# A change to a kernel

A Trainium2 kernel in Tile. Each change is traced through the code before it is run; then its result is given, and at the end why.

## The inputs

From the reference program:

~~~python
D_MODEL = 1024
BATCH = 1
SEQ = 1024
DEPTH = 2
GRID_W = 64
CTX_LEN = 256
HEAD_DIM = 64
Q_BLOCK = 128
WINDOW = 128
ROPE_THETA = 10000.0
EPS = 1e-6
NEG_INF = -1e30
A_Q_HEADS = 8
A_KV_HEADS = 2
A_GROUP = A_Q_HEADS // A_KV_HEADS
B_HEADS = 8
B_Q_RANK = 256
B_KV_RANK = 128
B_NOPE = 64
B_ROPE = 32
B_V = 64
C_Q_HEADS = 8
C_KV_HEADS = 2
C_GROUP = C_Q_HEADS // C_KV_HEADS
D_HEADS = 4
D_V = 2 * HEAD_DIM
EVEN_SIZES = (A_Q_HEADS * HEAD_DIM, A_KV_HEADS * HEAD_DIM, A_KV_HEADS * HEAD_DIM, B_Q_RANK, B_KV_RANK, B_ROPE)
ODD_SIZES = (C_Q_HEADS * HEAD_DIM, C_KV_HEADS * HEAD_DIM, C_KV_HEADS * HEAD_DIM,
             D_HEADS * 2 * HEAD_DIM, D_HEADS * 2 * HEAD_DIM, D_HEADS * D_V)
EVEN_IN = sum(EVEN_SIZES)
ODD_IN = sum(ODD_SIZES)
MIX_WIDTH = A_Q_HEADS * HEAD_DIM + B_HEADS * B_V
FFN_HIDDEN = -(-8 * D_MODEL // (3 * 256)) * 256
N_EVEN = (DEPTH + 1) // 2
N_ODD = DEPTH // 2
kernel_name = "hybrid_diffusion_prefix_trunk"
_drawn_inputs = setup_inputs
def setup_inputs(seed: int = 0) -> dict:
    key = jax.random.key(seed)
    ks = jax.random.split(key, 24)
    D = D_MODEL
    def nrm(k, shape, scale):
        return jax.random.normal(k, shape, jnp.float32) * scale
    return {
        "x": nrm(ks[0], (BATCH, SEQ, D), 1.0),
        "c": nrm(ks[1], (BATCH, D), 1.0),
        "ctx": nrm(ks[2], (BATCH, CTX_LEN, D), 1.0),
        "c_ctx": nrm(ks[3], (D,), 1.0),
        "ada_w": nrm(ks[4], (DEPTH, D, 6 * D), 0.5 * D ** -0.5),
        "ada_b": nrm(ks[5], (DEPTH, 6 * D), 0.02),
        "norm_g": 1.0 + nrm(ks[6], (DEPTH, 4, D), 0.1),
        "ffn_w_in": nrm(ks[7], (DEPTH, D, 2 * FFN_HIDDEN), D ** -0.5),
        "ffn_w_out": nrm(ks[8], (DEPTH, FFN_HIDDEN, D), FFN_HIDDEN ** -0.5),
        "ev_w_in": nrm(ks[9], (N_EVEN, D, EVEN_IN), D ** -0.5),
        "ev_sink": nrm(ks[10], (N_EVEN, A_Q_HEADS), 0.5),
        "ev_q_norm": 1.0 + nrm(ks[11], (N_EVEN, B_Q_RANK), 0.1),
        "ev_w_uq": nrm(ks[12], (N_EVEN, B_Q_RANK, B_HEADS * (B_NOPE + B_ROPE)), B_Q_RANK ** -0.5),
        "ev_kv_norm": 1.0 + nrm(ks[13], (N_EVEN, B_KV_RANK), 0.1),
        "ev_w_ukv": nrm(ks[14], (N_EVEN, B_KV_RANK, B_HEADS * (B_NOPE + B_V)), B_KV_RANK ** -0.5),
        "ev_w_out": nrm(ks[15], (N_EVEN, MIX_WIDTH, D), MIX_WIDTH ** -0.5),
        "od_w_in": nrm(ks[16], (N_ODD, D, ODD_IN), D ** -0.5),
        "od_qk_norm": 1.0 + nrm(ks[17], (N_ODD, 2, HEAD_DIM), 0.1),
        "od_lambda": nrm(ks[18], (N_ODD, 4, HEAD_DIM), 0.1),
        "od_subln": 1.0 + nrm(ks[19], (N_ODD, D_V), 0.1),
        "od_w_out": nrm(ks[20], (N_ODD, MIX_WIDTH, D), MIX_WIDTH ** -0.5),
    }
def setup_inputs(seed=0):
    import zlib
    import numpy as np
    out = dict(_drawn_inputs(seed))
    spreads = {}
    factors = {'ev_sink': 8.0, 'ev_q_norm': 6.746, 'od_qk_norm': 8.0, 'od_subln': 4.178}
    for name, (base, spread) in spreads.items():
        noise = np.random.default_rng([zlib.crc32(name.encode()), seed]).standard_normal(out[name].shape)
        drawn = base * np.exp(spread * noise) if base else spread * noise
        out[name] = __import__('jax').numpy.asarray(drawn.astype(out[name].dtype))
    for name, factor in factors.items():
        out[name] = (out[name] * factor).astype(out[name].dtype)
    return out
~~~

## The kernel

This version passes the check below. Parts that the changes do not touch are left out, as marked.

~~~python
import math
from collections import deque
from contextlib import ExitStack
import numpy as np
import concourse.bass as bass
import concourse.tile as tile
from concourse import mybir
F32 = mybir.dt.float32
F32R = mybir.dt.float32r
I32 = mybir.dt.int32
AF = mybir.ActivationFunctionType
ALU = mybir.AluOpType
AX = mybir.AxisListType
P = 128
D = 1024
KT = D // P
SEQ = 1024
CTX = 256
TOK = SEQ + CTX
HID = 2816
NJ = HID // P
EPS = 1e-6
NEG = -1e30
GRID_W = 64
LAM_INIT = 0.8 - 0.6 * math.exp(-0.3)
# ... lines 26 to 35 stand in the diff
WIDE, CAP = 1, 3.0
PPACE, OPACE, GPACE, FPACE, EPACE, DPACE = 0.3, 0.5, 0.6, 0.3, 0.5, 0.0
CHUNKS = {"a": (0, 512), "b": (512, 512), "c": (1024, 256)}
def f32(ap):
    return ap.bitcast(F32)
class FM:
    def __init__(self, pr, n, dt):
        self.n = n
        self.per = 1024 // n
        self.tiles = [pr.T(dt) for _ in range(KT // self.per)]
    def __getitem__(self, kt):
        o = (kt % self.per) * self.n
        return self.tiles[kt // self.per][:, o:o + self.n]
class Prog:
    def __init__(self, ctx, nc, tc, d, out):
        self.nc, self.tc, self.d, self.out = nc, tc, d, out
        self.cp = ctx.enter_context(tc.tile_pool(name="cp", bufs=1))
        self.sp = ctx.enter_context(tc.tile_pool(name="sp", bufs=24))
        self.tp = ctx.enter_context(tc.tile_pool(name="tp", bufs=44))
        self.up = ctx.enter_context(tc.tile_pool(name="up", bufs=13))
        self.pb = ctx.enter_context(tc.tile_pool(name="pb", bufs=8, space=bass.MemoryType.PSUM))
# ... lines 57 to 62 left out
        self.stored = {}
# ... lines 64 to 68 left out
    def T(self, dt=F32):
        return self.tp.tile([P, 1024], dt, tag="T", name=self.nm("T"))
    def U(self, dt=F32):
        return self.up.tile([P, 512], dt, tag="U", name=self.nm("U"))
# ... lines 73 to 75 left out
        return self.pb.tile([P, 512], F32, tag="b", name=self.nm("b"))
    def dram(self, shape, dt=F32R):
        return self.dp.tile(shape, dt, name=self.nm("scr"))
    def load(self, dst, src):
        self.nc.sync.dma_start(dst, src)
    def spill(self, dst, src):
        self.nc.gpsimd.dma_start(dst, src)
    def tick(self, us=2.0, share=1.0, wide=WIDE):
# ... lines 84 to 88 left out
        while self.credit > 0:
# ... lines 90 to 101 left out
    def long(self, g):
        self.seq.append([g, 0.0])
    def until(self, ready):
        while not ready():
            self.tick(2.0, wide=2)
    def drain(self):
        while self.bg or self.seq:
            self.tick()
    def drain_slow(self):
        while self.slow:
            self.run(self.slow.popleft())
    def defer(self, f, after):
        self.late.append([after, f])
    def age(self):
        for e in self.late:
            e[0] -= 1
        while self.late and self.late[0][0] <= 0:
            self.late.popleft()[1]()
    def flush(self):
        while self.late:
            self.late.popleft()[1]()
    @staticmethod
    def run(gen):
        for _ in gen:
            pass
# ... lines 127 to 146 left out
    def mm3(self, ps, terms):
        n = len(terms)
        for i, (wh, wl, xh, xl) in enumerate(terms):
# ... lines 150 to 152 left out
    def wload(self, src):
        raw = self.T()
        self.load(raw, src)
        return raw
    def wsplit(self, raw, w=1024):
        hi, lo = self.T(F32R), self.T(F32R)
        self.split(raw[:, :w], hi[:, :w], lo[:, :w])
        return hi, lo
    def setup(self):
        nc, d = self.nc, self.d
        self.par = self.cp.tile([P, NPAR], F32, name="par")
        self.load(self.par, d["par"])
        self.ident = self.cp.tile([P, P], F32, name="ident")
        self.load(self.ident, d["ident"])
# ... lines 167 to 173 left out
        self.silc = self.cp.tile([P, KT, 32], F32, name="silc")
# ... lines 175 to 179 left out
    def g_ada(self, l, g, ahead=2):
        nc, d = self.nc, self.d
        ws = {}
        def load(kt):
            ws[kt] = [self.T(), self.T()]
            for i in range(2):
                c0 = g * 2048 + i * 1024
                self.load(ws[kt][i], d["ada_w"][l, kt * P:(kt + 1) * P, c0:c0 + 1024])
        for kt in range(ahead):
            load(kt)
            if ahead < KT:
                yield
        yield
        ps = self.b()
        for kt in range(KT):
            if kt + ahead < KT:
                load(kt + ahead)
            for q in range(4):
                self.mm(ps[32 * q:32 * q + 32, :], self.silc[:, kt, :],
                        ws[kt][q // 2][:, (q % 2) * 512:(q % 2) * 512 + 512], kt == 0, kt == KT - 1)
                yield
            del ws[kt]
        sb = self.U()
        nc.scalar.copy(sb, ps)
        yield
# ... lines 205 to 226 left out
    def rstd(self, acc, n, dim, g=1, eng=None):
# ... lines 228 to 232 left out
        for t in range(nt):
            for i, a in enumerate(acc):
# ... lines 235 to 240 left out
        for _ in range(3):
# ... lines 242 to 246 left out
    def expand(self, cols):
        w = cols.shape[1]
        e = self.U()[:, :w * 64]
# ... lines 250 to 259 left out
    def sq_add(self, acc, x, n, k):
# ... lines 261 to 263 left out
        else:
            t = self.U()
            self.nc.scalar.activation(t[:, :n], x, AF.Square)
            self.tt(a[:, :n], a[:, :n], t[:, :n], ALU.add, eng=(self.nc.gpsimd, self.nc.vector)[k % len(acc)])
    def accs(self, w=1):
        return [self.U() for _ in range(w)]
    def sumsq(self, x, n, kts=KT, w=1):
# ... lines 271 to 274 left out
    def g_modnorm(self, x, n, A, Bv, put, acc=None, w=1):
        nc = self.nc
        if acc is None:
            acc = self.sumsq(x, n, w=w)
            yield -n / 512 * SQW / w
        cols = self.rstd(acc, n, D, eng=nc.vector if w > 1 else None)
        yield -RSW / w
# ... lines 282 to 284 left out
        for kt in range(KT + 1):
            if kt < KT:
                t[kt] = self.U()[:, :n]
                self.stt(t[kt], x[kt], A(kt), rb[:, :n])
# ... lines 289 to 291 left out
            if kt % 2:
                yield n / 512 * MNW
        put((hi, lo))
    def g_residual(self, y, acc, src, G, acc2):
# ... lines 296 to 298 left out
        def fetch(i):
            xs.append(self.T())
            rr = i * y.per * P
            self.load(xs[i].rearrange("p (k n) -> p k n", n=n),
                      src[rr:rr + y.per * P, :].rearrange("(k p) n -> p k n", p=P))
        fetch(0)
        yield -RSW
        rb = self.bcast(cols)
        for i in range(len(y.tiles)):
            if i + 1 < len(y.tiles):
                fetch(i + 1)
            for j in range(y.per):
                kt = i * y.per + j
# ... lines 312 to 315 left out
                if kt % 2:
                    yield n / 512 * RDW
# ... lines 318 to 323 left out
    def load_fm(self, src, c):
        n = CHUNKS[c][1]
        x = FM(self, n, F32)
        for i, t in enumerate(x.tiles):
            r = i * x.per * P
            self.load(t.rearrange("p (k n) -> p k n", n=n),
                      src[r:r + x.per * P, :].rearrange("(k p) n -> p k n", p=P))
        return x
    def store_fm(self, dst, x):
        n = x.n
        for i, t in enumerate(x.tiles):
            r = i * x.per * P
            self.later(lambda dst=dst[r:r + x.per * P, :].rearrange("(k p) n -> p k n", p=P),
                       t=t.rearrange("p (k n) -> p k n", n=n): self.nc.scalar.dma_start(dst, t), SFW)
    def rope(self, q, cos, sin, half, rows=P, n=512):
        mask = [(i + half) % (2 * half) + (i // (2 * half)) * 2 * half for i in range(32)]
        s = self.U()
        self.nc.vector.stream_shuffle(s[:rows, :n], q, mask)
# ... lines 342 to 344 left out
    def tabs(self, which, c, rows=P):
        t0, n = CHUNKS[c]
        ct, st = self.tab[which]
        return ct[:rows, t0:t0 + n], st[:rows, t0:t0 + n]
    def later(self, f, ticks=2):
        def g():
            for _ in range(ticks):
                yield
# ... lines 353 to 355 left out
        self.bg.append(g)
    def split_out(self, q, dst, c, r0, eng=None, done=None):
        t0, n = CHUNKS[c]
        rows = q.shape[0]
        t = self.T(F32R).rearrange("p (x n) -> p x n", x=2)[:rows, :, :n]
        self.nc.scalar.copy(t[:, 0], q)
        self.tt(t[:, 1], q, f32(t[:, 0]), ALU.subtract, eng=eng)
        def move():
            (self.nc.gpsimd if done else self.nc.scalar).dma_start(f32(dst[r0:r0 + rows, :, t0:t0 + n]), f32(t))
# ... lines 365 to 370 left out
    def proj(self, wsrc, order, h, evac, ahead=3):
        return Proj(self, wsrc, order, h, evac, ahead)
    def run_jobs(self, jobs):
        jobs = list(jobs)
        pv = deque()
        jobs[0].load()
        exps = []
        def turn(score, work):
            mx = score() if score else None
            todo = [pv.popleft() for _ in range(min(work, len(pv)))]
# ... lines 381 to 384 left out
            for i, (pre, main) in enumerate(todo):
# ... lines 386 to 390 left out
        for job in jobs:
            starts.append(starts[-1] + job.nslots())
        due = deque()
        for k, job in enumerate(jobs[:-1]):
            due.append((starts[k + 1] + jobs[k + 1].npieces() - 1 + job.delay(), job))
        slot = 0
        for idx, job in enumerate(jobs):
            if idx + 1 < len(jobs):
                jobs[idx + 1].load()
            for pieces, ex in job.s_steps():
                n = len(pieces)
                for i, piece in enumerate(pieces):
                    for e in exps[len(exps) * i // n:len(exps) * (i + 1) // n]:
                        e()
                    if due and due[0][0] <= slot:
                        pv.extend(due.popleft()[1].pv_steps())
                    left = max((due[0][0] if due else starts[-1]) - slot, 1)
                    turn(piece, min(2, (len(pv) + left // 2) // left))
                    slot += 1
                    self.tick()
                exps = ex
        owner = jobs[-1]
        for _, j in due:
            pv.extend(j.pv_steps())
        for e in exps:
            e()
        while self.bg:
            self.tick(0)
        pv.extend(owner.pv_steps())
        while pv:
            turn(None, 1)
            self.tick()
        self.flush()
class Proj:
    def __init__(self, pr, wsrc, order, h, evac, ahead):
        self.pr, self.wsrc, self.order, self.h, self.evac, self.ahead = pr, wsrc, order, h, evac, ahead
        self.first = list(dict.fromkeys(i for i, _ in order))
# ... lines 428 to 433 stand in the diff
            self.raws[i] = self.pr.T()
            self.pr.load(self.raws[i][:, :self.wsrc[i].shape[1]], self.wsrc[i])
# ... lines 436 to 442 stand in the diff
        for k in range(self.ahead):
            self.fetch(k)
# ... lines 445 to 465 stand in the diff
            hi, lo = self.h[c]
            ps = pr.b()
            pr.mm3(ps[:m, :n], [(wh[:, q * m:(q + 1) * m], wl[:, q * m:(q + 1) * m], hi[q], lo[q])
                                for q in range(KT)])
            self.evac(i, c, ps[:m, :n])
            if last[i] == k:
                del self.conv[i]
            pr.tick(n / 100, self.pace)
class Job:
    def __init__(self, pr, nq, full, passes, vt, loadf, epi, sinks=(), local=None, neglam=None, rout=None):
        self.pr, self.nq, self.full = pr, nq, full
        self.passes, self.vt, self.loadf, self.epi = passes, vt, loadf, epi
        self.sinks, self.local, self.neglam, self.rout = sinks, local, neglam, rout
    def load(self):
        if self.loadf:
            self.loadf()
    def npieces(self):
        return 2 if self.local is not None else 3 if self.full else 1
    def nslots(self):
# ... lines 485 to 487 left out
    def s_steps(self):
        pr = self.pr
        self.pb = []
        self.pc = pr.T() if self.local is None else None
# ... lines 492 to 502 left out
    def mms(self, si, qi, kind, a, b):
        pr = self.pr
        s = pr.b()[:, :b - a]
        passes = self.passes(si, qi)
        for pi, (lq, rk) in enumerate(passes):
            pr.mm(s, lq, rk(kind, a, b), pi == 0, pi == len(passes) - 1)
        return s
    def scores(self, si, qi):
        pr, nc = self.pr, self.pr.nc
# ... lines 512 to 515 left out
        parts = (("x", 0, 512), ("x", 512, 1024), ("c", 0, 256)) if self.full else (("c", 0, 256),)
        np_ = len(parts)
        own = {}
        def piece(i):
            s = self.mms(si, qi, *parts[i])
            st.append(s)
# ... lines 522 to 531 left out
        def ex(i):
            kind, a, b = parts[i]
            if i == 0:
# ... lines 535 to 540 left out
                if si == 0:
                    own["x"] = pr.T() if self.full else None
                    self.pb.append(own["x"])
                    own["c"] = self.pc[:, qi * 256:(qi + 1) * 256]
                else:
                    own["x"], own["c"] = pr.T(), pr.U()[:, :256]
# ... lines 547 to 549 left out
            if i == np_ - 1:
                st.clear()
# ... lines 552 to 554 left out
    def combine(self, qi, pb1, pc1, s):
        pr, nc = self.pr, self.pr.nc
# ... lines 557 to 562 left out
        pb, pc = self.pb[qi], self.pc[:, qi * 256:(qi + 1) * 256]
        def rest():
# ... lines 565 to 569 left out
        pr.later(rest, 1)
    def sums(self):
        pr, nc = self.pr, self.pr.nc
# ... lines 573 to 587 left out
        src = self.r[:, 4:4 + self.nq]
# ... lines 589 to 591 left out
        self.pr.nc.vector.reciprocal(out=dst, in_=src)
    def s_local(self, qi):
        pr, nc = self.pr, self.pr.nc
# ... lines 595 to 600 left out
        def local():
            s = self.mms(0, qi, "x", lo * P, lo * P + w)
            pb = pr.T()
            self.pb.append(pb)
            return lambda: nc.vector.tensor_tensor_reduce(
                out=pb[:, 256:256 + w], in0=s, in1=pr.mask[:, mc:mc + w], scale=1.0, scalar=-3.0e38,
# ... lines 607 to 627 left out
    def keys(self):
        if self.local is not None:
            ks = []
            for kt in range(8):
                qs = [q for q in range(self.nq) if abs(self.local + q - kt) <= 1]
                if qs:
                    ks.append((kt, qs[0], qs[-1] + 1))
            return ks + [(8, 0, self.nq), (9, 0, self.nq)]
        return [(kt, 0, self.nq) for kt in (range(10) if self.full else (8, 9))]
    def pv_steps(self):
        pr, nc = self.pr, self.pr.nc
# ... lines 639 to 642 left out
        def tr(j):
# ... lines 644 to 648 left out
            hi, lo = pr.U(F32R), pr.U(F32R)
# ... lines 650 to 679 left out
                pv(j - lag)
            if j == n + lag - 1:
                self.epi(self, st.pop("o"))
        return [(lambda j=j: pre(j), lambda j=j: main(j)) for j in range(n + lag)]
def even_mixer(pr, h, OT, pre_out):
    nc, d = pr.nc, pr.d
    QA, KA, QN, QP, KN, KP = (pr.dram([rows, 2, TOK]) for rows in (512, P, 512, 256, 512, 32))
    tabA = [pr.T(), pr.T()]
    tabB = [pr.T(), pr.T()]
    pr.tab = {"A": tabA, "B": tabB}
    VA = [pr.T(F32R) for _ in range(5)]
    va = lambda kt: VA[kt // 2][:, (kt % 2) * 512:(kt % 2) * 512 + 384]
    cq, cqn, ckvn = {}, {}, {}
    def rope(q, c, which, half, rows=P):
        if c != "c":
            n = CHUNKS[c][1]
            cs, sn = pr.tabs(which, c, rows)
            pr.rope(q, cs, sn, half, rows, n)
    def norm_split(x, kts, n, dim, col, put):
        acc = pr.sumsq(x, n, kts)
        yield
        cols = pr.rstd(acc, n, dim)
        yield
        rb = pr.bcast(cols)
        out = []
        w = kts * n
        if 2 * w <= 1024:
            t = pr.T(F32R)
            his, los = t[:, :w], t[:, w:2 * w]
        else:
            his, los = pr.T(F32R), pr.T(F32R)
        for kt in range(kts):
            hi, lo = his[:, kt * n:(kt + 1) * n], los[:, kt * n:(kt + 1) * n]
            g = pr.par[:, col + kt:col + kt + 1]
            pr.stt(x[kt], x[kt], g, rb[:, :n])
            pr.split(x[kt], hi, lo)
            out.append((hi, lo))
        put(out)
    def evac(i, c, ps):
        t0, n = CHUNKS[c]
        if i < 4:
            q = pr.U()[:, :n]
            nc.scalar.activation(q, ps, AF.Copy, scale=0.125)
            rope(q, c, "A", 16)
            pr.later(lambda: pr.split_out(q, QA, c, i * P))
        elif i == 4:
            q = pr.U()[:, :n]
            nc.scalar.copy(q, ps)
            rope(q, c, "A", 16)
            pr.later(lambda: pr.split_out(q, KA, c, 0))
        elif i == 5:
            v = pr.U()[:, :n]
# ... lines 732 to 735 left out
            for t in range(n // P):
                vt = va(t0 // P + t).rearrange("p (k x) -> p k x", k=2)
# ... lines 738 to 741 left out
        elif i < 8:
            if i == 6:
                t = pr.T()
                cq[c] = [t[:, :n], t[:, n:2 * n]]
            nc.scalar.copy(cq[c][i - 6], ps)
            if i == 7:
                pr.bg.append(norm_split(cq.pop(c), 2, n, 256, C_QN, lambda o: cqn.__setitem__(c, o)))
        elif i == 8:
            x = pr.U()[:, :n]
            nc.scalar.copy(x, ps)
            pr.bg.append(norm_split([x], 1, n, 128, C_KVN, lambda o: ckvn.__setitem__(c, o)))
        else:
            q = pr.U()[:32, :n]
            nc.scalar.copy(q, ps)
            rope(q, c, "B", 8, 32)
            pr.later(lambda: pr.split_out(q, KP, c, 0))
    ws = [d["ev_in"][i] for i in range(9)] + [d["ev_kpe"]]
    lead = (6, 7, 8, 9, 4)
    order = [(i, c) for c in "cab" for i in lead] + [(i, c) for i in (0, 1, 2, 3, 5) for c in "cab"]
    pj = pr.proj(ws, order, h, evac)
    pj.load()
    yield
# ... lines 764 to 778 stand in the diff
        for c in "cab":
            t0, n = CHUNKS[c]
            ps = pr.b()[:, :n]
            q = pr.U()[:, :n]
            if i < 6:
                pr.mm3(ps, [(wq[k][0][:, i * P:(i + 1) * P], wq[k][1][:, i * P:(i + 1) * P],
                             cqn[c][k][0], cqn[c][k][1]) for k in range(2)])
                nc.scalar.activation(q, ps, AF.Copy, scale=sb)
                if i >= 4:
                    rope(q, c, "B", 8)
                ds, r0 = (QN, i * P) if i < 4 else (QP, (i - 4) * P)
            else:
                j = i - 6
                pr.mm3(ps, [(wkv[0][:, j * P:(j + 1) * P], wkv[1][:, j * P:(j + 1) * P], *ckvn[c][0])])
                nc.scalar.copy(q, ps)
                ds, r0 = KN, j * P
            pr.tick(0)
            pr.later(lambda q=q, ds=ds, c=c, r0=r0: pr.split_out(q, ds, c, r0), 1)
    pr.tick(0)
    VB = {}
    for c in "cab":
        t0, n = CHUNKS[c]
        xh, xl = ckvn[c][0]
        for t in range(n // P):
            ps = pr.b()
            s = slice(t * P, (t + 1) * P)
            vh, vl = wkv[0][:, 512:1024], wkv[1][:, 512:1024]
            pr.mm(ps, xh[:, s], vh, True, False)
            pr.mm(ps, xh[:, s], vl, False, False)
            pr.mm(ps, xl[:, s], vh, False, True)
            vb = pr.T(F32R)
            VB[t0 // P + t] = vb
            v4 = vb.rearrange("p (h x) -> p h x", x=256)
            src = ps.rearrange("p (h e x) -> p h e x", e=2, x=64)
            nc.scalar.copy(v4[:, :, 0:64], src[:, :, 0])
            nc.scalar.copy(v4[:, :, 192:256], src[:, :, 1])
            pr.sub(v4[:, :, 64:128], src[:, :, 0], f32(v4[:, :, 0:64]))
            pr.sub(v4[:, :, 128:192], src[:, :, 1], f32(v4[:, :, 192:256]))
    cqn.clear()
    ckvn.clear()
    pr.tab = None
    mask = pr.U()
    pr.load(mask[:, :384], d["mask"])
    pr.mask = mask
    jobs = []
    K, Q = {}, {}
    def load_a(hd):
        kv = hd // 4
        if hd % 4 == 0:
            K["A", kv] = load_dup(pr, KA, kv * 64)
        q = Q["A", hd] = (pr.T(F32R), pr.U(F32R))
        src = QA[hd * 64:hd * 64 + 64].rearrange("r x n -> x r n")
        pr.load(f32(q[0]), f32(src[:, :, 0:SEQ]))
        pr.load(f32(q[1][:, :CTX]), f32(src[:, :, SEQ:TOK]))
    def load_b(hd):
        t = [pr.T(F32R) for _ in range(5)]
        for j, nope, pe, p0 in ((0, QN, QP, hd * 32), (2, KN, KP, 0)):
            for r0, src in ((0, nope[hd * 64:hd * 64 + 64]), (64, pe[p0:p0 + 32])):
                r = slice(r0, r0 + src.shape[0])
                for x in range(2):
                    pr.load(f32(t[j + x][r]), f32(src[:, x, 0:SEQ]))
                pr.load(f32(t[4][r, j * 256:(j + 2) * 256].rearrange("p (x n) -> p x n", x=2)),
                        f32(src[:, :, SEQ:TOK]))
        Q["B", hd] = t
    def passes_a(hd, c, i0, qi):
        kt = K["A", hd // 4]
        q = Q["A", hd][c == "c"][:, (i0 + qi) * P:(i0 + qi + 1) * P]
        return [(q, lambda k, a, b, x=x: kt[2][:, x * 256 + a:x * 256 + b] if k == "c" else kt[x][:, a:b])
                for x in range(2)]
    def passes_b(hd, c, i0, qi):
        t = Q["B", hd]
        def lq(j):
            if c == "c":
                return t[4][:96, j * 256 + qi * P:j * 256 + (qi + 1) * P]
            return t[j][:96, (i0 + qi) * P:(i0 + qi + 1) * P]
        def rk(j):
            return lambda k, a, b: t[4][:96, j * 256 + a:j * 256 + b] if k == "c" else t[j][:96, a:b]
        return [(lq(0), rk(2)), (lq(0), rk(3)), (lq(1), rk(2))]
    for p in range(8):
        A = p < 4
        h0 = 2 * (p % 4)
        ps = passes_a if A else passes_b
        pair = Pair(pr, OT, p)
        def loadf(h0=h0, A=A):
            for e in range(2):
                (load_a if A else load_b)(h0 + e)
        if A:
            vt = lambda kt, e, h0=h0: va(kt)[:, (h0 // 4) * 192 + 64 * e:(h0 // 4) * 192 + 64 * e + 128]
            vc = lambda kt, vt=vt: [(vt(kt, 0), "hl", 0, 2), (vt(kt, 1), "hl", 2, 4)]
        else:
            vt = lambda kt, e, h0=h0: VB[kt][:, (h0 + e) * P:(h0 + e + 1) * P]
            vc = lambda kt, vt=vt: [(vt(kt, 0), "hl", 0, 2), (vt(kt, 1), "hl", 2, 4)]
        jobs.append(Job(pr, 4, False, lambda si, qi, ps=ps, h0=h0: ps(h0 + qi // 2, "c", 0, qi % 2), vc, loadf,
                        pair.epi("c"), [(h0, 0, 2), (h0 + 1, 2, 4)] if A else [], rout=pair.rout("c")))
        for c, i0 in (("a", 0), ("b", 4)):
            for e in range(2):
                jobs.append(Job(pr, 4, not A, lambda si, qi, ps=ps, hd=h0 + e, c=c, i0=i0: ps(hd, c, i0, qi),
                                lambda kt, vt=vt, e=e: [(vt(kt, e), "hl", 0, 4)], None, pair.epi(c, e),
                                [(h0 + e, 0, 4)] if A else [], i0 if A else None, rout=pair.rout(c, e)))
    jobs[-1].loadf = lambda: pr.long(pre_out())
    pr.slow.extend(pr.g_ada(l, g) for l, g in ((0, 1), (0, 2), (1, 0)))
    pr.run_jobs(jobs)
    pr.mask = None
    pr.drain()
class Pair:
    def __init__(self, pr, OT, row):
        self.pr, self.OT, self.row = pr, OT, row
        self.st = {}
# ... lines 887 to 896 left out
    def epi(self, c, e=None):
        pr, nc = self.pr, self.pr.nc
        t0, n = CHUNKS[c]
        def f(job, o):
            st = self.state(c)
            if "t" not in st:
                st["t"] = pr.T()
            mv = st["t"][:, 512:512 + n]
            x = pr.U()
            nc.scalar.copy(x, o)
            for h in (0, 1) if e is None else (e,):
                xh = x[:, h * n:(h + 1) * n] if e is None else x
                a, b = (0, 64) if h == 0 else (64, 0)
                pr.load(mv[a:a + 64], xh[b:b + 64])
                st["x", h] = xh[a:a + 64]
                st["n"] += 1
            if st["n"] == 2:
                pr.defer(lambda: self.fin(c), 5)
        return f
    def fin(self, c):
        pr, nc = self.pr, self.pr.nc
        t0, n = CHUNKS[c]
# ... lines 919 to 925 left out
        def last():
            rb = pr.bcast(e, 2)
            pr.mul(main, main, rb[:, :n])
            pr.defer(lambda: store_out(pr, self.OT, self.row, c, main), 2)
        pr.defer(last, 9)
def store_out(pr, OT, row, c, x):
    def done():
        pr.stored[c] = pr.stored.get(c, 0) + 1
    pr.split_out(x, OT, c, row * P, pr.nc.gpsimd, done)
def odd_mixer(pr, h, OT, pre_out):
    nc, d = pr.nc, pr.d
    QC, KC, QD, KD = (pr.dram([rows, 2, t]) for rows, t in ((512, SEQ), (P, TOK), (512, SEQ), (512, TOK)))
    tabA = [pr.T(), pr.T()]
    pr.tab = {"A": tabA}
    w, s = pr.U(), pr.S()
    pr.load(w[:, 256:512], d["lam"])
# ... lines 942 to 951 left out
    def rope(q, c):
        if c != "c":
            cs, sn = pr.tabs("A", c)
            pr.rope(q, cs, sn, 16, P, CHUNKS[c][1])
    def qknorm(q, c, col, scale, out):
        n = CHUNKS[c][1]
        sq = pr.U()
        nc.scalar.activation(sq[:, :n], q, AF.Square)
        yield
        cols = pr.rstd([sq], n, 64, 2)
        e = pr.expand(cols)
        yield
        yield
# ... lines 965 to 970 left out
        yield
        out()
    def evac(i, c, ps):
        t0, n = CHUNKS[c]
        q = pr.U()[:, :n]
        if i < 4:
            nc.scalar.copy(q, ps)
            pr.bg.append(qknorm(q, c, 0, 0.125, lambda: pr.split_out(q, QC, c, i * P)))
        elif i == 4:
            nc.scalar.copy(q, ps)
            pr.bg.append(qknorm(q, c, 1, 1.0, lambda: pr.split_out(q, KC, c, 0)))
        elif i < 9:
            nc.scalar.activation(q, ps, AF.Copy, scale=0.125)
            rope(q, c)
            pr.later(lambda: pr.split_out(q, QD, c, (i - 5) * P))
        else:
            nc.scalar.copy(q, ps)
            rope(q, c)
            pr.later(lambda: pr.split_out(q, KD, c, (i - 9) * P))
    ws = [d["od_qk"][i] for i in range(13)]
    qorder = lambda i: "ab" if i in (0, 1, 2, 3, 5, 6, 7, 8) else "cab"
    lead = (4, 9, 10, 11)
# ... lines 993 to 1015 stand in the diff
    for c in "cab":
        t0, n = CHUNKS[c]
        hi, lo = h[c]
        for t in range(n // P):
            kt = t0 // P + t
            if kt % 2 == 0:
                VC[kt // 2] = pr.T(F32R)
            VD[kt] = pr.T(F32R)
            s = slice(t * P, (t + 1) * P)
            for hf in range(2):
                ps = pr.b()[:, :320]
                for k in range(KT):
                    wh, wl = wv[hf][k]
                    pr.mm(ps, hi[k][:, s], wh, k == 0, False)
                    pr.mm(ps, hi[k][:, s], wl, False, False)
                    pr.mm(ps, lo[k][:, s], wh, False, k == KT - 1)
                vd = VD[kt][:, hf * 512:(hf + 1) * 512].rearrange("p (h x) -> p h x", h=2)
                src = ps[:, 0:256].rearrange("p (h x) -> p h x", h=2)
                nc.scalar.copy(vd[:, :, 0:128], src)
                pr.sub(vd[:, :, 128:256], src, f32(vd[:, :, 0:128]))
                vc = vcs(kt)[:, hf * 192:(hf + 1) * 192]
                nc.scalar.copy(vc[:, 0:64], ps[:, 256:320])
                nc.scalar.copy(vc[:, 128:192], ps[:, 256:320])
                pr.sub(vc[:, 64:128], ps[:, 256:320], f32(vc[:, 0:64]))
# ... lines 1040 to 1045 stand in the diff
        if h0 % 4 == 0:
            K["C", h0 // 4] = load_dup(pr, KC, (h0 // 4) * 64)
        for e in range(2):
            q = Q["C", h0 + e] = pr.T(F32R)
            pr.load(f32(q), f32(QC[(h0 + e) * 64:(h0 + e + 1) * 64].rearrange("r x n -> x r n")))
    def load_d(hd):
        for s in range(2):
            K["D", hd, s] = load_dup(pr, KD, (2 * hd + s) * 64)
            q = Q["D", hd, s] = pr.T(F32R)
            r0 = (2 * hd + s) * 64
            pr.load(f32(q), f32(QD[r0:r0 + 64].rearrange("r x n -> x r n")))
    for p in range(4):
        pair = Pair(pr, OT, p)
        h0, kv = 2 * p, p // 2
        for c, i0 in (("a", 0), ("b", 4)):
            for e in range(2):
                def passes(si, qi, hd=h0 + e, kv=kv, i0=i0):
                    return stack_passes(Q["C", hd], K["C", kv], i0 + qi)
                def vt(kt, kv=kv, e=e):
                    return [(vcs(kt)[:, kv * 192 + 64 * e:kv * 192 + 64 * e + 128], "hl", 0, 4)]
                jobs.append(Job(pr, 4, True, passes, vt, (lambda h0=h0: load_c(h0)) if c == "a" and e == 0 else None,
                                pair.epi(c, e), rout=pair.rout(c, e)))
    for hd in range(4):
        for c, i0 in (("a", 0), ("b", 4)):
            def passes(si, qi, hd=hd, i0=i0):
                return stack_passes(Q["D", hd, si], K["D", hd, si], i0 + qi)
            def vt(kt, hd=hd):
                return [(VD[kt][:, hd * 256:hd * 256 + 128], "hl", 0, 4),
                        (VD[kt][:, hd * 256 + 128:hd * 256 + 256], "h", 0, 4)]
            def epi(job, o, hd=hd, c=c):
                t, sq = pr.U(), pr.U()
# ... lines 1077 to 1085 left out
                def s3(cols):
                    rb = pr.bcast(cols)
                    pr.stt(t, t, subg, rb)
                    pr.defer(lambda: store_out(pr, OT, 4 + hd, c, t), 2)
                pr.defer(s1, 1)
            jobs.append(Job(pr, 4, True, passes, vt, (lambda hd=hd: load_d(hd)) if c == "a" else (lambda: pr.slow.extend(pr.g_ada(l, g) for l, g in ((1, 1), (1, 2)))) if hd == 0 else None, epi,
                            neglam=neglam))
    jobs[-1].loadf = lambda: pr.long(pre_out())
    pr.run_jobs(jobs)
    pr.drain()
def load_dup(pr, src, r0):
    kt = [pr.T(F32R) for _ in range(3)]
    r = src[r0:r0 + 64]
    for o in (0, 64):
        for x in range(2):
            pr.load(f32(kt[x][o:o + 64]), f32(r[:, x, 0:SEQ]))
        pr.load(f32(kt[2][o:o + 64, 0:512].rearrange("p (x n) -> p x n", x=2)), f32(r[:, :, SEQ:TOK]))
    return kt
def stack_passes(q, kt, i):
    lq = q[:, i * P:(i + 1) * P]
    return [(lq, lambda k, a, b, x=x: kt[2][:, x * 256 + a:x * 256 + b] if k == "c" else kt[x][:, a:b])
            for x in range(2)]
class OutFFN:
    def __init__(self, pr, l, chunks, OT, xsrc, put_x, next_norm, slow=None):
        self.pr, self.l, self.chunks, self.OT = pr, l, chunks, OT
        self.xsrc, self.put_x, self.next_norm, self.slow = xsrc, put_x, next_norm, slow
        self.X1 = pr.dram([D, TOK], F32)
        self.h2, self.y, self.acc, self.oh = {}, {}, {}, {}
        self.raws, self.conv, self.act, self.yacc = {}, {}, {}, {}
        self.first, self.rest = chunks[:-1], chunks[-1]
        ws = [pr.d["w_out"][l, i] for i in range(KT)]
        skew = 3 if len(chunks) > 2 else 0
        order = [(i + (skew if k == 0 else 0), c) for i in range(-skew, KT) for k, c in enumerate(self.first)]
# ... lines 1119 to 1124 stand in the diff
    def load_o(self, c):
        pr = self.pr
        assert pr.stored[c] == KT
        pr.stored[c] = 0
        t0, n = CHUNKS[c]
        per = 512 // n
        tiles = []
        for i in range(KT // per):
            t = pr.T(F32R)
# ... lines 1134 to 1140 stand in the diff
        self.p1.start()
        for c in self.chunks:
            while pr.stored.get(c) != KT:
                yield -0.1
            self.load_o(c)
            yield 2.0
    def after(self, c):
        pr, l = self.pr, self.l
        n = CHUNKS[c][1]
        y = self.y.pop(c)
        acc2 = pr.accs()
        yield from pr.g_residual(y, self.acc.pop(c), self.xsrc(c), pr.vec(pr.der[l], 1, c), acc2)
        pr.store_fm(self.view(self.X1, c), y)
        yield from pr.g_modnorm(y, n, pr.vec(pr.der[l], 2, c), pr.mvec(l, 3, c),
                                lambda o: self.h2.__setitem__(c, o), acc2)
    def evac(self, i, c, ps):
        pr = self.pr
        n = CHUNKS[c][1]
        if i == 0:
            self.y[c], self.acc[c] = FM(pr, n, F32), pr.accs()
        pr.nc.scalar.copy(self.y[c][i], ps)
        pr.sq_add(self.acc[c], self.y[c][i], n, i)
        if i == KT - 1:
            self.oh.pop(c)
            pr.long(self.after(c))
    def fetch(self, kind, j):
        d, l = self.pr.d, self.l
        if j < NJ:
            src = d["ffn_out"][l, j * P:(j + 1) * P, :] if kind == "o" else d["ffn_in"][l, j + NJ * (kind == "u")]
            self.raws[kind, j] = self.pr.wload(src)
    def cv(self, kind, j):
        if j < NJ and (kind, j) in self.raws:
            self.conv[kind, j] = self.pr.wsplit(self.raws.pop((kind, j)))
    def begin(self):
        for k in "gu":
            self.fetch(k, 0)
        for k in "gu":
            self.cv(k, 0)
        for k in "ogu":
            self.fetch(k, k != "o")
    def gu(self, j, c):
        pr = self.pr
# ... lines 1183 to 1185 left out
        for kind in "gu":
            wh, wl = self.conv[kind, j]
            ps[kind] = pr.b()[:, :n]
            pr.mm3(ps[kind], [(wh[:, k * P:(k + 1) * P], wl[:, k * P:(k + 1) * P], hi[k], lo[k])
                              for k in range(KT)])
            pr.tick(n / 100, GPACE if j < 2 else FPACE if j < NJ - 2 else EPACE)
        sg = pr.U()[:, :n]
        pr.nc.scalar.activation(sg, ps["g"], AF.Silu)
        pr.mul(sg, sg, ps["u"])
        ah, al = pr.U(F32R)[:, :n], pr.U(F32R)[:, :n]
        pr.split(sg, ah, al)
        self.act[j, c] = (ah, al)
    def down(self, j, c):
        pr = self.pr
# ... lines 1200 to 1205 left out
        wh, wl = self.conv["o", j]
        y = self.yacc[c]
        for f in range(KT):
# ... lines 1209 to 1218 left out
    def finish(self, c):
        pr = self.pr
# ... lines 1221 to 1223 left out
        yield from pr.g_residual(y, self.acc.pop(c), self.view(self.X1, c), pr.vec(pr.der[self.l], 3, c), acc2)
        self.put_x(c, y)
        if self.next_norm:
            yield from self.next_norm(c, y, acc2)
    def run(self, hook=None):
        pr, first, rest = self.pr, self.first, self.rest
        pr.drain_slow()
        self.p1.run((len(first) * KT - 2, self.p2.start))
        self.p2.run((KT - 3, self.begin))
        if self.slow:
            pr.slow.append(pr.g_ada(*self.slow))
        order = [(j, c) for j in (0, 1) for c in first] + [(j, rest) for j in (0, 1)]
        order += [(j, c) for j in range(2, NJ - 2) for c in self.chunks]
        order += [(j, c) for c in self.chunks for j in (NJ - 2, NJ - 1)]
        started = -1
        for k, (j, c) in enumerate(order):
            pr.until(lambda: c in self.h2)
            if (j, c) == (NJ - 2, self.chunks[0]):
                pr.drain_slow()
            if (j, c) == (NJ - 1, rest) and hook:
                hook()
            if j > started:
                started = j
                self.cv("o", j)
                if j:
                    for kind in "gu":
                        self.fetch(kind, j + 1)
                self.fetch("o", j + 1)
            if k + 1 < len(order) and order[k + 1][0] > started:
                for kind in "gu":
                    self.cv(kind, order[k + 1][0])
            self.gu(j, c)
            if j > 0:
                self.down(j - 1, c)
            if j == NJ - 1:
                self.down(j, c)
                self.h2.pop(c)
                pr.long(self.finish(c))
def program(ctx, nc, tc, d, out):
    pr = Prog(ctx, nc, tc, d, out)
    pr.setup()
    src0 = {"a": d["xT"][:, 0:512], "b": d["xT"][:, 512:1024], "c": d["ctxT"]}
    h0, h1 = {}, {}
    OT0, OT1 = pr.dram([D, 2, TOK]), pr.dram([D, 2, TOK])
    X2 = pr.dram([D, TOK], F32)
    def norm0(c, x):
        return pr.g_modnorm(x, CHUNKS[c][1], pr.vec(pr.der[0], 0, c), pr.mvec(0, 0, c),
                            lambda o: h0.__setitem__(c, o), w=2)
# ... lines 1272 to 1274 left out
    def put2(c, x):
        t0, n = CHUNKS[c]
        if c != "c":
            pr.store_fm(X2[:, t0:t0 + n], x)
    def put3(c, x):
        t0, n = CHUNKS[c]
        pr.store_fm(out[:, t0:t0 + n], x)
    f0 = OutFFN(pr, 0, "cab", OT0, lambda c: src0[c], put2, norm1)
    f1 = OutFFN(pr, 1, "ab", OT1, lambda c: X2[:, CHUNKS[c][0]:CHUNKS[c][0] + CHUNKS[c][1]], put3, None)
    m0 = even_mixer(pr, h0, OT0, f0.g_pre)
    m1 = odd_mixer(pr, h1, OT1, f1.g_pre)
    xs = {"c": pr.load_fm(src0["c"], "c")}
    ada = pr.g_ada(0, 0, KT)
# ... lines 1288 to 1295 left out
    pr.run(ada)
    for g in norms:
        pr.long(g)
    pr.run(m0)
    f0.run(lambda: next(m1))
    pr.run(m1)
    f1.run()
    pr.drain()
def rope_tables(dim, half):
    f = (np.float32(10000.0) ** (-np.arange(half, dtype=np.float32) / np.float32(half))).astype(np.float32)
    t = np.arange(SEQ)
    pos = [(t // GRID_W).astype(np.float32), (t % GRID_W).astype(np.float32)]
    cos, sin = np.zeros((P, SEQ), np.float32), np.zeros((P, SEQ), np.float32)
# ... lines 1309 to 1314 left out
def constants():
# ... lines 1316 to 1318 left out
    mask = np.zeros((P, 384), np.float32)
    mask[:, 0:128] = np.where(k >= q, 0.0, NEG)
    mask[:, 256:384] = np.where(k <= q, 0.0, NEG)
    return {"cosA": cA, "sinA": sA, "cosB": cB, "sinB": sB, "mask": mask, "ident": np.eye(P, dtype=np.float32)}
def columns(w):
    n = w.shape[1] // P
    return np.ascontiguousarray(w.reshape(KT, P, n, P).transpose(2, 1, 0, 3)).reshape(n, P, KT * P)
def layout(i):
    a = {k: np.asarray(v) for k, v in i.items()}
    o = constants()
    o["xT"] = np.ascontiguousarray(a["x"][0].T)
    o["ctxT"] = np.ascontiguousarray(a["ctx"][0].T)
    o["ada_w"] = a["ada_w"]
    par = np.zeros((P, NPAR), np.float32)
    fm = lambda v: v.reshape(-1, P).T
# ... lines 1334 to 1346 left out
    o["ev_kpe"] = np.ascontiguousarray(ev[:, 1152:].reshape(KT, P, 32).transpose(1, 0, 2)).reshape(P, KT * 32)
    uq = a["ev_w_uq"][0].reshape(256, 8, 96)
    o["w_uq"] = np.concatenate([uq[:, :, :64].reshape(256, 512), uq[:, :, 64:].reshape(256, 256)], 1)
    ukv = a["ev_w_ukv"][0].reshape(128, 8, 128)
    o["w_ukv"] = np.concatenate([ukv[:, :, :64].reshape(128, 512), ukv[:, :, 64:].reshape(128, 512)], 1)
# ... lines 1352 to 1358 left out
    o["od_v"] = np.stack([np.ascontiguousarray(v.reshape(KT, P, 320).transpose(1, 0, 2)).reshape(P, KT * 320)
                          for v in halves])
    return o
def kernel(**inputs):
    import concourse.bacc as bacc
    from concourse.bass_utils import run_bass_kernel_spmd
# ... lines 1365 to 1370 left out
    out = nc.dram_tensor("out_0_dram", (D, SEQ), F32, kind="ExternalOutput").ap()
# ... lines 1372 to 1375 left out
    return np.ascontiguousarray(r.results[0]["out_0_dram"].T)[None]
~~~

## The check

Each version is built for the chip and then run in the instruction-level simulator with its race detector on. The run must end, and the outputs must be finite and agree with the reference within bounds. A version can fail by a data race, a semaphore race, a deadlock, NaN or inf, wrong values, a read of memory that it has not written, or a refusal by the build. The simulator fills memory that was never written with NaN and refuses most reads of bytes that still belong to an earlier tile. Tile gives a tile its slot at its first write; tiles of one tag take their slots in the order in which the code first writes them, while other ready work may be reordered; a deadlock over slots is found when the kernel is built.

## Change 1, to the kernel above

~~~diff
--- before.py
+++ after.py
@@ -26,10 +26,16 @@
 C_NG, C_AB, C_QN, C_KVN, C_QK, C_SUB, C_SINK, C_CC = 0, 64, 160, 162, 163, 165, 166, 174
 NPAR = 190
 LAG = 2
+UPK, UPN = 4, 3
+WVK, WVN = 3, 6
+NEAR, ONEAR, N1 = 2, (3, 2), 3
 SPW = 2
 SFW = 2
 ALAG = 3
 DLAG = 2
+UPK, UPN = 4, 3
+WVK, WVN = 3, 6
+NEAR, ONEAR, N1 = 2, (3, 2), 3
 SPW = 2
 SFW = 2
 SQW, RSW, MNW, RDW = 7.0, 4.0, 2.2, 3.2
@@ -428,6 +434,7 @@
         self.raws, self.conv = {}, {}
         self.started = False
         self.pace = PPACE
+        self.near = NEAR
     def fetch(self, k):
         if k < len(self.first):
             i = self.first[k]
@@ -436,7 +443,7 @@
     def cv(self, k):
         if k < len(self.first):
             i = self.first[k]
-            if i not in self.conv:
+            if i in self.raws:
                 self.conv[i] = self.pr.wsplit(self.raws.pop(i), self.wsrc[i].shape[1])
     def load(self):
         self.started = True
@@ -445,21 +452,23 @@
     def start(self):
         if not self.started:
             self.load()
-        self.cv(0)
-    def run(self, mid=None):
+        for i2, _ in self.order[:max(self.near, 1)]:
+            self.cv(self.first.index(i2))
+    def run(self, *mids):
         pr, order = self.pr, self.order
         self.start()
         last = {i: k for k, (i, _) in enumerate(order)}
         seen = 0
         for k, (i, c) in enumerate(order):
             pr.until(lambda: c in self.h)
-            if mid and k == mid[0]:
-                mid[1]()
+            for at, f in mids:
+                if k == at:
+                    f()
             if i in self.first[seen:seen + 1]:
                 seen += 1
                 self.fetch(seen + self.ahead - 1)
-            if k + 1 < len(order) and order[k + 1][0] in self.first[seen:seen + 1]:
-                self.cv(seen)
+            for i2, _ in order[k + 1:k + 1 + self.near]:
+                self.cv(self.first.index(i2))
             wh, wl = self.conv[i]
             m = self.wsrc[i].shape[1] // KT
             n = CHUNKS[c][1]
@@ -764,15 +773,17 @@
     for tl, nm in zip(tabA + tabB, ("cosA", "sinA", "cosB", "sinB")):
         pr.load(tl, d[nm])
     yield
-    pj.run()
+    raw, up = [], []
+    def mid():
+        if not raw:
+            for k, (src, w) in enumerate(((d["w_uq"][0:P], 768), (d["w_uq"][P:2 * P], 768), (d["w_ukv"], 1024))):
+                raw.append((pr.T(), w))
+                pr.load(raw[k][0][:, :w], src)
+    pj.run((len(order) - UPK, mid), (len(order) - 1, lambda: up.extend(pr.wsplit(*raw[k]) for k in range(UPN))))
     for c in "cab":
         h.pop(c)
-    raw = [pr.T(), pr.T(), pr.T()]
-    pr.load(raw[0][:, :768], d["w_uq"][0:P])
-    pr.load(raw[1][:, :768], d["w_uq"][P:2 * P])
-    pr.load(raw[2], d["w_ukv"])
-    wq = [pr.wsplit(raw[k], 768) for k in range(2)]
-    wkv = pr.wsplit(raw[2])
+    up.extend(pr.wsplit(*raw[k]) for k in range(UPN, 3))
+    wq, wkv = up[:2], up[2]
     pr.drain()
     sb = (64 + 32) ** -0.5
     for i in range(10):
@@ -993,23 +1004,26 @@
     order = [(i, c) for i in lead for c in "ca"] + [(i, "b") for i in lead] + \
         [(i, c) for i in (12, 0, 1, 2, 3, 5, 6, 7, 8) for c in qorder(i)]
     pj = pr.proj(ws, order, h, evac)
+    pj.near = N1
     pj.load()
     yield
     pj.start()
     for tl, nm in zip(tabA, ("cosA", "sinA")):
         pr.load(tl, d[nm])
-    pj.run()
+    vparts = []
+    def vload(p):
+        k0, k1 = ((0, 3), (3, 6), (6, 8))[p % 3]
+        raw = pr.T()
+        w = (k1 - k0) * 320
+        pr.load(raw[:, :w], d["od_v"][p // 3][:, k0 * 320:k1 * 320])
+        vparts.append(pr.wsplit(raw, w))
+    pj.run((len(order) - WVK, lambda: [vload(p) for p in range(WVN)]))
     pr.drain()
     pr.tab = None
-    wv = []
-    for hf in range(2):
-        parts = []
-        for k0, k1 in ((0, 3), (3, 6), (6, 8)):
-            raw = pr.T()
-            w = (k1 - k0) * 320
-            pr.load(raw[:, :w], d["od_v"][hf][:, k0 * 320:k1 * 320])
-            parts.append(pr.wsplit(raw, w))
-        wv.append([tuple(t[:, (k % 3) * 320:(k % 3) * 320 + 320] for t in parts[k // 3]) for k in range(KT)])
+    for p in range(WVN, 6):
+        vload(p)
+    wv = [[tuple(t[:, (k % 3) * 320:(k % 3) * 320 + 320] for t in vparts[hf * 3 + k // 3]) for k in range(KT)]
+          for hf in range(2)]
     VC = [None] * 5
     VD = {}
     vcs = lambda kt: VC[kt // 2][:, (kt % 2) * 512:(kt % 2) * 512 + 384]
@@ -1040,6 +1054,7 @@
             pr.tick()
         h.pop(c)
     wv.clear()
+    vparts.clear()
     jobs = []
     K, Q = {}, {}
     def load_c(h0):
@@ -1119,30 +1134,30 @@
         self.p1 = pr.proj(ws, [(i, c) for i, c in order if 0 <= i < KT], self.oh, self.evac)
         self.p2 = pr.proj(ws, [(i, self.rest) for i in range(KT)], self.oh, self.evac)
         self.p1.pace = self.p2.pace = OPACE
+        self.p1.near = self.p2.near = ONEAR[l]
     def view(self, t, c):
         t0, n = CHUNKS[c]
         return t[:, t0:t0 + n]
     def load_o(self, c):
         pr = self.pr
-        assert pr.stored[c] == KT
-        pr.stored[c] = 0
         t0, n = CHUNKS[c]
         per = 512 // n
         tiles = []
-        for i in range(KT // per):
-            t = pr.T(F32R)
-            src = self.OT[i * per * P:(i + 1) * per * P, :, t0:t0 + n]
-            for k in range(per):
-                tiles.append(t[:, k * 2 * n:(k + 1) * 2 * n].rearrange("p (x n) -> p x n", x=2))
-                pr.load(f32(tiles[-1]), f32(src[k * P:(k + 1) * P]))
+        for i in range(KT):
+            while pr.stored.get(c, 0) < (KT - 1 if i < KT - 1 else KT):
+                yield -0.1
+            if i % per == 0:
+                t = pr.T(F32R)
+            o = i % per * 2 * n
+            tiles.append(t[:, o:o + 2 * n].rearrange("p (x n) -> p x n", x=2))
+            (pr.load if i < KT - 1 else pr.spill)(f32(tiles[i]), f32(self.OT[i * P:(i + 1) * P, :, t0:t0 + n]))
+        pr.stored[c] = 0
         self.oh[c] = tuple([t[:, x] for t in tiles] for x in range(2))
     def g_pre(self):
         pr = self.pr
         self.p1.start()
         for c in self.chunks:
-            while pr.stored.get(c) != KT:
-                yield -0.1
-            self.load_o(c)
+            yield from self.load_o(c)
             yield 2.0
     def after(self, c):
         pr, l = self.pr, self.l
~~~

### Trace

1. The diff in order.
 - Constants UPK, UPN, WVK, WVN, NEAR, ONEAR, N1 are added, and printed twice.
 - `Proj` gains `near`. `cv` now tests `raws`, `start` converts several weights, and `run` takes several hooks and converts `near` orders ahead (tag T).
 - `even_mixer` loads and splits w_uq and w_ukv inside `pj.run` (T).
 - `odd_mixer` loads od_v inside `pj.run` (T), sets near 3 and clears `vparts`.
 - - `OutFFN` gets near (3, 2), and `load_o` becomes a generator that reads OT rows 0..6 once seven rows are stored and the last row once all eight are. The last row goes through `spill`.

2. Constants: both copies hold the same values, and `SPW = SFW = 2` is repeated in the same way. This is harmless.

3. Can `cv` skip a weight that is later needed, giving a KeyError at `self.conv[i]`? `load` fetches indices 0, 1, 2. On first meeting index s, `seen` is s+1 and `fetch(seen + self.ahead - 1)` fetches s+3, before the conversion loop. Three orders ahead reach at most three new indices, s+3 at most. For p1 of layer 0 (skew 3) the order is (0,c),(1,c),(2,c),(3,c),(0,a),(4,c),(1,a)... Start converts 0, 1, 2. k=0 fetches 3 and converts it, k=2 converts 4, and k=4 converts 5. Each was fetched first. At the end, after `del self.conv[i]`, the weight is no longer in `raws`, so it is not converted again. A second `start` is harmless for the same reason.

4. Even hooks: `order` has 15 + 15 = 30 entries, and the tail is i = 0, 1, 2, 3, 5 with three chunks each. k=26 is (3,b) and k=29 is (5,b). `mid` runs at 26 and the splits at 29. With UPN = 3 the later `up.extend` adds nothing. `up[:2]` holds pairs whose first 768 columns are written. The readers use `i * P` with i < 6, so 768 columns. `up[2]` is split over 1024 columns, and readers reach column 1024. Nothing unwritten is read.

5. T slots there, of 44. At k=26: h is 8+8+4 = 20, tabs 4, cqn 2+2+1 = 5, ckvn 3, so 32. The VA tiles get slots only at i = 5. Weight 5 was converted at k=25, since its second next order is (5,c). Conversions 3 and 5 add 4 and the new raws add 3, which gives 39. At k=29 h["c"] (4) and h["a"] (8) have had their last matmuls, so six split tiles fit beside the three VA tiles. A split that waits for a slot waits only on matmuls already in the code. This closes.

6. Odd hooks: the order ends (7,a),(7,b),(8,a),(8,b), so len-3 is (7,b). `vload` for p = 0..5 gives widths 960, 960, 640 twice, as the removed loop did. `vparts[hf * 3 + k // 3]` with k = 0..7 picks parts 0, 0, 0, 1, 1, 1, 2, 2, the same mapping. Slots: h 20, tabs 2, conversions 7 and 8 four, od_v twelve, one raw: 39, plus short `split_out` tiles. `vparts.clear()` drops the extra references. During the lead, near 3 holds four converted weights (8), raws 3, h 20 and tabs 2, with y and its source tiles still in the residual: about 39. This fits.

7. `load_o` and DRAM order. Are rows 0..6 surely the ones stored when `stored` reaches 7? Even rows are pairs 0..7, each passing through defers of 5, 9 and 2 and then `split_out`; pairs are several jobs apart, and `late` is popped from the left. Odd rows 0..3 come from pairs and rows 4..7 from heads. A different delay may swap rows 3 and 4, but row 6 stands a whole head before row 7 on one path. The count rises through `done`; its call is on left-out lines, which the old version relied on too. The store is therefore in the code before the read, and Tile tracks the OT tile. The Trainium skill's DMA page says two DMAs are not ordered by their queue; here the generated wait orders them, not the queue.

8. Shapes in `load_o`: for n = 512, per = 1, o = 0 and `2 * n` = 1024. For n = 256, per = 2 and o = 0 or 512. Rows `i * P` match. The gpsimd copy goes float32 to float32 through `f32`, so there is no cast. `stored[c] = 0` comes after all eight reads, so layer 1 starts at zero. The only printed caller uses `yield from`.

9. T pressure at the even tail is the serious question: does holding seven OT tiles of "a" early starve the last job? `pre_out` begins when the second-last job starts. Near 3 gives 6 conversion tiles; c takes 4. "a" already has seven rows, so 7 tiles are taken once c is complete. Late in job (b,e1): VB 10, head e1 operands 5 (those of e0 have had their last score), 6 + 4 + 7, pb/pc of (b,e0) 5 and of (b,e1) 5, pair tiles 2. The sum is 44, exactly the limit, and a `split_out` tile makes 45.

10. Is that a cycle? The tile which would wait is the last pb of (b,e1) or a small store. It waits on (b,e0)'s pb, freed by its transposes and PV steps. These need PSUM banks and U tiles, not T. A score held back keeps three of eight banks, leaving five. The older pb tiles thus can be released, and the wait ends. Left-out lines decide how much of the three slow `g_ada` streams (up to 6 T each) remains then; eight pairs of ticks come before it.

11. The odd tail: VD 10, K/Q of one head 8, p1 two conversions and one raw 5, OT "a" 7, pb of two jobs 10, second-softmax tiles about 3: 43. Again tight, with transient tiles freed by `combine`. "b" is loaded only after "a" completes, which needs the last head's a job.

12. P2 hooks: `p2.start` at the end of p1 converts three weights in layer 0 and two in layer 1 instead of one; `begin` at k=5 adds the FFN weights. The increase is one or two tiles, and they are freed by matmuls whose operands are already loaded. `p1.run((..., ...))` passes one tuple to `*mids`, which fits.

13. Weighing: no wrong index, unwritten byte or unordered access was found. The riskiest new access is the early OT read, closed by `pr.stored.get(c, 0) < (KT - 1 if i < KT - 1 else KT)` plus the in-order stores. The remaining danger is a slot deadlock at the tails of the mixers, where the sums reach 43 to 45 of 44 but the waits lead to work that needs no T slot. The forecast is a pass, with deadlock as the main alternative.

Verdict before the run: it passes the check (chance of passing: 66 in 100).

### Result

The version deadlocked.

~~~text
DeadlockException: Deadlock detected!
Tile b2176_8399 (needed by I-8400, InstMatmult from kernel.py::152) is waiting for a slot of tag 'b' of pool 'pb' (bufs=8); all of that tag's slots are held by b2143_8285, b2150_8309, b2154_8325, b2158_8339, b2167_8362, b2168_8369, b2172_8381, b2173_8387.
Tile T2120_8228 (needed by I-8361, InstActivation from kernel.py::557) is waiting for a slot of tag 'T' of pool 'tp' (bufs=44); all of that tag's slots are held by T1926_7499, T1927_7500, T1928_7501, T1929_7502, T1930_7503, T1931_7516, T1932_7517, T1933_7518, T1934_7519, T1935_7520, T2063_8012, T2078_8058, T2093_8115, T2106_8169, T2125_8233, T2130_8249, T2131_8250, T2132_8253, T2133_8254, T2134_8257, T2135_8258, T2136_8261, T2137_8264, T2138_8267, T2139_8270, T2141_8280, T2149_8307, T2160_8347, T2161_8349, T2162_8351, T2163_8353, T2164_8355, T2165_8357, T2166_8359, T404_2128, T406_2137, T408_2 [cut]
If the tiles on a line above must be live at the same time, raise bufs= for their tag or give some of them another tag.
  line 1387, in kernel: with tile.TileContext(nc) as tc, ExitStack() as ctx:
~~~

## Trying a fix

Step 9 found this shortage; its placement and step 10's dismissal fail. T2160 to T2166 look like the seven "a" rows, taken one job earlier, while T1926 to T1935 serve both heads. T2120, likely that job's `pc`, waits; blocked scores fill `pb`. Non-final chunks must wait for their eighth row.

~~~diff
--- before.py
+++ after.py
@@ -1145,5 +1145,5 @@
         tiles = []
         for i in range(KT):
-            while pr.stored.get(c, 0) < (KT - 1 if i < KT - 1 else KT):
+            while pr.stored.get(c, 0) < (KT - 1 if c == self.rest and i < KT - 1 else KT):
                 yield -0.1
             if i % per == 0:
~~~

Without the seven rows the second-last even job needs about 41 to 43 T tiles of 44. Row 7 of "a" passes defers of 5, 9 and 2 turns after its last PV, so "a" and then seven rows of "b" should arrive after the last scores, where PV frees slots without needing T. Near 3 stays. The risks are left-out delays that finish "a" earlier, and small transient tiles; a pass is somewhat more likely than not. Chance of passing: 66 in 100.

The patched version passed the check.

The run confirms that holding back the "a" rows removes the deadlock; the patched version was not run on a chip. The patch cures the fault. It gives up the early row reads for every chunk but the last; near 3 stays. The forecast's counts and its timing of "a" and "b" rest on left-out lines such as `delay()` and the turns of `age`, and a pass does not prove them. No other printed place needs the same mend.

## Why change 1 failed

The deciding rule, a slot at first write and first writes of one tag in code order, comes from the statement of Tile under "The check". OT tiles of "c" and "a" taken during `run_jobs` are released only by the matmuls of `p1.run`, later in the code. Before the change, `while pr.stored.get(c) != KT` stood before any tile of a chunk, so "a" held no slot until its last row was stored, and `p1.start` split one weight instead of three.

On a chip. The build stops while the instructions are being ordered, so no program exists and nothing reaches a chip.

The trace in hindsight. Step 9 suspected the right shortage but put the peak "Late in job (b,e1)". `pre_out` begins at the start of the second-last job, (b,e0), when both heads' operands are still needed: ten tiles where the step counted five.

Step 10 is wrong too. It says "A score held back keeps three of eight banks, leaving five" and that the wait ends. It did not follow the later scores, transposes and outputs, which share tag "b" and are first written in code order. It also named "the last pb of (b,e1) or a small store" as the waiting tile. The printed `self.pc = pr.T() if self.local is None else None` makes a tile at the start of the job, while its slice `own["c"]` is filled by a later piece, so early OT loads can be written ahead of it.

The trace should have asked what frees the seventeen tiles held for `p1`. Step 13 then repeated that the waits lead to work needing no T slot.

To carry over. When a change takes a later phase's tiles earlier from a shared Tile tag, add them to the peak of the phase still running, with each tile placed at its first write. If the sum exceeds `bufs`, check that some holder can be released by work that does not itself depend on the waiting tile.
